# A change to a kernel

A Trainium2 kernel in raw Bass. Each change is traced through the code before it is run; then its result is given, and at the end why.

## The inputs

From the reference program:

~~~python
D_MODEL = 1024
BATCH = 1
SEQ = 256
DEPTH = 2
HEAD_DIM = 64
N_HEADS_A = 4
N_HEADS_B = 4
N_HEADS_C = 4
N_HEADS_D = 4
WA = N_HEADS_A * HEAD_DIM
WB = N_HEADS_B * HEAD_DIM
WC = N_HEADS_C * HEAD_DIM
WD = N_HEADS_D * HEAD_DIM
MIX_WIDTH = WA + WB + WC + WD
DIFF_HALF = HEAD_DIM // 2
Q_BLOCK = 128
MOBA_BLOCK = 256
MOBA_TOPK = 3
DSA_Q_RANK = 128
DSA_KV_RANK = 128
IDX_HEADS = 4
IDX_DIM = 64
DSA_TOPK_MAX = 256
T5_BUCKETS = 32
T5_MAX_DIST = 128
N_BIAS_HEADS = N_HEADS_A + N_HEADS_B + N_HEADS_D
D_FF = 2816
CONV_WIDTH = 3
EPS = 1e-6
NEG = -1e30
SPLIT_SIZES = (WA, WA, WA,
               WB, WB, WB,
               WC, WC, WC, N_HEADS_C, WC,
               DSA_Q_RANK, DSA_KV_RANK, IDX_DIM, IDX_HEADS)
IN_COLS = sum(SPLIT_SIZES)
kernel_name = "hybrid_parallel_heads_diff_moba_fox_dsa_convffn"
_drawn_inputs = setup_inputs
def setup_inputs(seed: int = 0) -> dict:
    key = jax.random.key(seed)
    ks = jax.random.split(key, 20)
    f32 = jnp.float32
    def nrm(k, shape, scale):
        return jax.random.normal(k, shape, f32) * scale
    return {
        "x": nrm(ks[0], (BATCH, SEQ, D_MODEL), 1.0),
        "c": nrm(ks[1], (BATCH, D_MODEL), 1.0),
        "w_ada": nrm(ks[2], (DEPTH, D_MODEL, 6 * D_MODEL), D_MODEL ** -0.5),
        "b_ada": nrm(ks[3], (DEPTH, 6 * D_MODEL), 0.02),
        "norm1_gain": 1.0 + nrm(ks[4], (DEPTH, D_MODEL), 0.02),
        "w_in": nrm(ks[5], (DEPTH, D_MODEL, IN_COLS), D_MODEL ** -0.5),
        "f_bias": 2.0 + nrm(ks[6], (DEPTH, N_HEADS_C), 0.5),
        "diff_lambda": nrm(ks[7], (DEPTH, 4, DIFF_HALF), 0.1),
        "diff_subln_gain": 1.0 + nrm(ks[8], (DEPTH, HEAD_DIM), 0.02),
        "w_dq_up": nrm(ks[9], (DEPTH, DSA_Q_RANK, WD), DSA_Q_RANK ** -0.5),
        "w_didx_q": nrm(ks[10], (DEPTH, DSA_Q_RANK, IDX_HEADS * IDX_DIM), DSA_Q_RANK ** -0.5),
        "w_dkv_up": nrm(ks[11], (DEPTH, DSA_KV_RANK, 2 * WD), DSA_KV_RANK ** -0.5),
        "w_out": nrm(ks[12], (DEPTH, MIX_WIDTH, D_MODEL), MIX_WIDTH ** -0.5),
        "t5_table": nrm(ks[13], (T5_BUCKETS, N_BIAS_HEADS), 0.5),
        "norm2_gain": 1.0 + nrm(ks[14], (DEPTH, D_MODEL), 0.02),
        "w_ffn_up": nrm(ks[15], (DEPTH, D_MODEL, 2 * D_FF), D_MODEL ** -0.5),
        "ffn_conv_w": nrm(ks[16], (DEPTH, CONV_WIDTH, 2 * D_FF), CONV_WIDTH ** -0.5),
        "ffn_conv_b": nrm(ks[17], (DEPTH, 2 * D_FF), 0.02),
        "w_ffn_down": nrm(ks[18], (DEPTH, D_FF, D_MODEL), D_FF ** -0.5),
        "final_gain": 1.0 + nrm(ks[19], (D_MODEL,), 0.02),
    }
def setup_inputs(seed=0):
    import zlib
    import numpy as np
    out = dict(_drawn_inputs(seed))
    spreads = {}
    factors = {'norm1_gain': 4.199,
     'diff_lambda': 3.941,
     'diff_subln_gain': 7.942,
     'norm2_gain': 2.919,
     'ffn_conv_b': 3.515,
     'final_gain': 2.887}
    for name, (base, spread) in spreads.items():
        noise = np.random.default_rng([zlib.crc32(name.encode()), seed]).standard_normal(out[name].shape)
        drawn = base * np.exp(spread * noise) if base else spread * noise
        out[name] = __import__('jax').numpy.asarray(drawn.astype(out[name].dtype))
    for name, factor in factors.items():
        out[name] = (out[name] * factor).astype(out[name].dtype)
    return out
~~~

## The kernel

This version passes the check below. Parts that the changes do not touch are left out, as marked.

~~~python
import math
from contextlib import ExitStack
import concourse.bass as bass
import numpy as np
from concourse import mybir
F32 = mybir.dt.float32
F32R = mybir.dt.float32r
ACT = mybir.ActivationFunctionType
ALU = mybir.AluOpType
AX = mybir.AxisListType
P = 128
EPS = 1e-6
BIG = 1e30
TAKEN = -3e38
D_MODEL, SEQ, DEPTH, D_FF = 1024, 256, 2, 2816
HEAD, HALF, HEADS = 64, 32, 4
GROUP = HEADS * HEAD
KT = D_MODEL // P
TT = SEQ // P
UC = 256
# ... lines 21 to 23 left out
TOPK = min(256, SEQ // 4)
REPEAT = 32
C_FC = 9 * GROUP
IN_COLS = C_FC + HEADS + GROUP + 2 * P + HEAD + HEADS
TAIL = IN_COLS - C_FC
T_GC, T_LAT = HEADS, HEADS + GROUP
T_KIDX = T_LAT + 2 * P
T_WIDX = T_KIDX + HEAD
# ... lines 32 to 34 left out
NI = len(IN_UNITS)
NO = D_MODEL // UC
PER_LAYER = NI + NO + 3 * STEPS
RAW = 3
MAPS = [(0, h, c) for h in range(4) for c in range(2)] + [(g, h, 0) for g in (1, 3, 2) for h in range(4)]
TURNS = [0, 1, 3, 2]
OUT_K = [k for g in TURNS for k in (2 * g, 2 * g + 1)]
NM = len(MAPS)
# ... lines 43 to 48 stand in the diff
SCALE = [HALF ** -0.5, HEAD ** -0.5, HEAD ** -0.5, HEAD ** -0.5]
V_BADA, V_N1, V_N2, V_CB = 0, 48, 56, 64
V_W0, V_W1 = 128, 128 + 2 * FT
V_W2, V_FIN = 256, 256 + 2 * FT
VROWS = [64 + 2 * FT, 4 * FT, 2 * FT + KT]
def bucket_rows():
    y = np.arange(384)
    dist = SEQ - 1 - y
# ... lines 57 to 61 left out
    rows = np.zeros((BUCKETS + 1, 384), np.float32)
    rows[bucket, y] = dist >= 0
    rows[BUCKETS] = dist < 0
    return rows
# ... lines 66 to 84 left out
def direct_units():
    units = [("ada", 0, u) for first in range(0, SETUP_ADA, 2) for u in pair_units(0, first)]
    for l in range(DEPTH):
        for e in layer_schedule(l):
            if e[0] == "latents":
                units.append(("dsa", l, 0))
            elif e[0] == "pair":
# ... lines 92 to 96 left out
    return units
def layer_schedule(l):
    s = []
    pairs = [("pair", l, u) for u in range(PAIR_FROM[l], PAIR_TO, 2)]
    late = list(pairs)
    gap = GAP_PAIRS.get(2 * l, [])
    choose = [("choose", r) for r in range(TOPK // 8)]
# ... lines 104 to 120 stand in the diff
        s.extend(("probs", v) for v in scored)
        values(turned)
        turned = scored
        m = at[0]
        at[0] += 2
        scored = [m // 2] if MAPS[m][0] == 0 else [m - HEADS, m + 1 - HEADS]
# ... lines 127 to 133 stand in the diff
        s.append(choose.pop(0))
    def pair():
        s.append(late[0])
    def pair_turn():
        s.append(("pair_turn",) + late.pop(0)[1:])
    if l == 0:
        s += [("unit", 0, 6, KT), ("evac", 0), ("split_hi", 3), ("unit", 1, 6, KT), ("evac", 1), ("unit", 2, 6, KT),
              ("evac", 2), ("narrow", 0), ("split_lo", 3), ("latents_norm", 0), ("split_hi", 4), ("split_lo", 4),
              ("forget", 0), ("unit", 3, 0, KT), ("evac", 3), ("latents", 0), ("split_hi", 5), ("split_lo", 5)]
    else:
# ... lines 144 to 146 left out
        s += [("split_hi", 3), ("latents_norm", 0), ("split_lo", 3), ("unit", 2, 0, 4)]
        s += [("pair_turn",) + p for p in gap[0:1]]
        s += [("unit", 2, 4, KT), ("evac", 2), ("latents", 0)]
        s += [("pair_turn",) + p for p in gap[1:2]]
        s += [("split_hi", 4), ("split_lo", 4)]
        s += [("split_hi", 5), ("split_lo", 5), ("forget", 0)]
        s += [("unit", 3, 0, KT), ("evac", 3), ("latents_up", 0)]
    def first_half(i):
        s.append(("unit", i, 0, KT // 2))
    def second_half(i):
        s.extend([("unit", i, KT // 2, KT), ("evac", i)])
    if l:
        split(6)
    first_half(4)
    if l == 0:
        s.append(("latents_up", 0))
        split(6)
    second_half(4)
    s += [("index", 0), ("index", 1), ("forget_up", 0), ("index", 2), ("index", 3)]
    split(7)
    first_half(5)
    maps()
    second_half(5)
# ... lines 170 to 229 stand in the diff
    s.append(("split_hi", NI + 2))
    s += [("probs", m) for m in scored]
    s += [("unit", NI, 0, 2), ("turn", 1), ("split_lo", NI + 2)]
    values(turned)
    s += [("unit", NI + 1, 0, 2), ("turn", 2)]
    values(scored)
    pair()
    s += [("unit", NI, 2, 4), ("unit", NI + 1, 2, 4)]
    pair_turn()
    s += [("unit", NI, 4, 6), ("turn", 3), ("unit", NI + 1, 4, 6), ("unit", NI + 2, 0, 3)]
    assert not late and not choose and at[0] == NM
    for i, k0 in ((NI, 6), (NI + 1, 6), (NI + 2, 3), (NI + 3, 0)):
        s.append(("unit", i, k0, KT))
        if i + RAW < NI + NO + 2:
            s.append(("split_hi", i + RAW))
        s.append(("resid", i - NI))
        if i + RAW < NI + NO + 2:
            s.append(("split_lo", i + RAW))
    s.append(("mean", NO - 1))
    return s
def trunk(nc, x, c, w_ada, b_ada, norm1_gain, w_in, f_bias, diff_lambda, diff_subln_gain, w_dq_up,
# ... lines 251 to 253 left out
    DSLOTS = 4
# ... lines 255 to 257 left out
    with ExitStack() as ctx:
        def sb(name, shape, dt=F32):
            return ctx.enter_context(nc.sbuf_tensor(name, shape, dt))
        def sem(name):
            return ctx.enter_context(nc.semaphore(name))
        bank = [ctx.enter_context(nc.psum_tensor(f"bank{i}", [P, 512], F32)) for i in range(8)]
# ... lines 264 to 275 left out
        v_sb = sb("v_sb", [P, 4, TT, GROUP])
        tail = sb("tail", [P, TT, TAIL])
        bias = sb("bias", [P, 3 * HEADS, SEQ])
# ... lines 279 to 281 left out
        heads_out = sb("heads_out", [P, 4, TT, GROUP])
# ... lines 283 to 292 left out
        upto = sb("upto", [P, SEQ])
# ... lines 294 to 296 left out
        lam_ex = sb("lam_ex", [P, DEPTH * 2])
        nlam = sb("nlam", [P, DEPTH])
        gain64 = sb("gain64", [P, DEPTH, HEAD])
        fb = sb("fb", [P, DEPTH, HEADS])
        tab = sb("tab", [BUCKETS + 1, 3 * HEADS])
        lat_ss = sb("lat_ss", [P, 4])
        fz = sb("fz", [P, 4, TT * HEADS])
# ... lines 304 to 309 stand in the diff
        c_rows = sb("c_rows", [KT, P])
        pair = sb("pair", [P, TT, 4, HEAD])
        half = sb("half", [P, 8])
        nrm = sb("nrm", [P, TT * HEADS])
        score = sb("score", [P, 3, P])
        toeplitz = nc.dram_tensor("toeplitz", (3 * HEADS, REPEAT, 384), F32, kind="Internal").ap()
        soft = [work[:, 384 * i:384 * i + 384].rearrange("p (b k) -> p b k", b=3) for i in range(3)]
        probT = [work[:, 1152 + 384 * i:1536 + 384 * i].rearrange("p (b q) -> p b q", b=3) for i in range(3)]
        heads_flat = heads_out[:, :, :, :].rearrange("p g t n -> p (g t n)")
        relu = [heads_flat[:, 512 + 384 * i:896 + 384 * i].rearrange("p (b k) -> p b k", b=3) for i in range(2)]
        latT = heads_flat[:, 0:512].rearrange("p (w t) -> p w t", w=2)
        narrow = work[0:NARROW, 768:768 + SEQ]
        ki_twice = work[:, 1664:1920].rearrange("p (t a d) -> p t a d", t=TT, a=2)
        latn = work[:, 1152:1664].rearrange("p (t w d) -> p t w d", t=TT, w=2)
        lf_wide = v_sb[:, 1:3, :, :].rearrange("p g t n -> p (g t n)").rearrange("p (c q) -> p c q", c=TT * HEADS)
# ... lines 325 to 327 left out
        wide = work[:, 0:KT * SEQ].rearrange("p (k t) -> p k t", k=KT)
# ... lines 329 to 331 left out
        x_tok = heads_out[:, :, :, :].rearrange("p g t n -> p (g t n)").rearrange("p (t n) -> p t n", t=TT)
        rows_in = v_sb[:, 0:3, :, :].rearrange("p g t n -> p (g t n)")[:, 0:DEPTH * 384].rearrange(
            "p (l r n) -> p l r n", l=DEPTH, r=3)
        rstd = bank[7][:, SEQ:2 * SEQ]
        final = v_sb[:, :, :, :].rearrange("p g t n -> p (g t n)").rearrange("p (k t) -> p k t", k=KT)
# ... lines 337 to 360 left out
        unit_used = sem("unit_used")
# ... lines 362 to 373 left out
        first_half = sem("first_half")
# ... lines 375 to 381 left out
        in_read = sem("in_read")
# ... lines 383 to 400 left out
        own_ready = sem("own_ready")
        low_ready = sem("low_ready")
        exp_ready = sem("exp_ready")
        t_ready = sem("t_ready")
        pt_act = sem("pt_act")
        pt_dve = sem("pt_dve")
        pv_ready = sem("pv_ready")
# ... lines 408 to 413 stand in the diff
        up_ready = sem("up_ready")
        gate_exp = sem("gate_exp")
        finT_ready = sem("finT_ready")
        down_ready = sem("down_ready")
        sub_done = sem("sub_done")
        sub_ss = sem("sub_ss")
        sub_root = sem("sub_root")
        turn_hi = sem("turn_hi")
# ... lines 422 to 430 left out
        def unit_no(l, i):
            return PER_LAYER * l + i
# ... lines 433 to 457 left out
        def turn_into(n):
            s = slice(2 * TURNS[n], 2 * TURNS[n] + 2)
            return (mlp_hi[:, :, :], mlp_lo[:, :, :]) if n == 0 else (act_hi[:, s, :], act_lo[:, s, :])
# ... lines 461 to 473 left out
        for l in range(DEPTH):
            for e in schedules[l]:
                if e[0] == "pair":
# ... lines 477 to 485 left out
        multiplied_no = {k: n for n, k in enumerate(k for k in sum_no if k not in scaled_no)}
        product_no = {}
        for e in DIRECT:
            if e[0] == "dsa" or e[1:] not in sum_no:
                product_no[e] = len(product_no)
        SC = HEADS + NM
        turn_order = []
# ... lines 493 to 499 stand in the diff
        act_frees, dve_frees, freed_by = 0, 0, []
        for n, k in enumerate(turn_order):
            if k[0] == "turn":
                freed_by.append(("lo", k[1]))
            elif n % 2 == 0:
                act_frees += 1
                freed_by.append(("act", act_frees))
            else:
                dve_frees += 1
                freed_by.append(("dve", dve_frees))
        def wait_turned(eng, l, n, slack=0):
            kind, k = freed_by[n]
            if kind == "act":
                eng.wait_ge(pt_act, act_frees * l + k)
            elif kind == "dve":
                eng.wait_ge(pt_dve, dve_frees * l + k)
            else:
                eng.wait_ge(turn_lo, 4 * l + k + 1)
        block = ctx.enter_context(nc.Block())
        @block.sync
        def _(sp):
            def rows(t, first, src, n):
                sp.dma_start(rows_in[first:first + n, :, t, :], src.rearrange("l (r n) -> r l n", n=P)).then_inc(
                    rows_sem[min(t, 1)], 16)
            def load_direct(a):
# ... lines 525 to 527 left out
                slot = direct[a % DSLOTS]
# ... lines 529 to 532 left out
                else:
                    sp.dma_start(slot[:, 0:256], w_dq_up[l]).then_inc(direct_in[a % DSLOTS], 16)
                    sp.dma_start(slot[:, 256:512], w_didx_q[l]).then_inc(direct_in[a % DSLOTS], 16)
                    sp.dma_start(slot[:, 512:1024], w_dkv_up[l]).then_inc(direct_in[a % DSLOTS], 16)
            def load_unit(l, i):
# ... lines 538 to 541 left out
                if i < NI:
                    kind, g, width = IN_UNITS[i]
                    c0 = C_FC + g if kind == "tail" else 3 * GROUP * g + GROUP * "qkv".index(kind)
                    src = w_in[l].rearrange("(k p) n -> p k n", p=P)[:, :, c0:c0 + width]
                    dst = dst[:, 0:KT * width].rearrange("p (k n) -> p k n", k=KT)
                else:
                    src = w_out[l].rearrange("(k p) n -> p k n", p=P)[:, :, (i - NI) * UC:(i - NI + 1) * UC]
                    dst = dst[:, :].rearrange("p (k n) -> p k n", k=KT)
                sp.dma_start(dst, src).then_inc(raw_in[n % RAW], 16)
            def load_mlp(l, o, what, j):
# ... lines 552 to 554 left out
                if what == "down":
                    src = w_ffn_down[l, j * UC:(j + 1) * UC, :].rearrange("(f p) n -> p f n", p=P)
                    dst = dst[:, :].rearrange("p (f n) -> p f n", f=2)
                else:
                    c0 = j * UC + (D_FF if what == "value" else 0)
                    src = w_ffn_up[l].rearrange("(k p) n -> p k n", p=P)[:, :, c0:c0 + UC]
                    dst = dst[:, :].rearrange("p (k n) -> p k n", k=KT)
                sp.dma_start(dst, src).then_inc(raw_in[n % RAW], 16)
            def load_bias():
                sp.wait_ge(toep_out, 16)
                for q in range(0, P, REPEAT):
                    sp.dma_start(bias[q:q + REPEAT, :, :],
                                 bass.AP(tensor=toeplitz.tensor, offset=P - 1 - q,
                                         ap=[[384 - 1, REPEAT], [384 * REPEAT, 3 * HEADS], [1, SEQ]])).then_inc(
# ... lines 569 to 636 left out
        def _(pool):
# ... lines 638 to 647 left out
            nc.gpsimd.affine_select(out=upto[:, :], in_=upto[:, :], compare_op=ALU.is_ge, fill=0.0, base=0,
                                    pattern=[[1, SEQ]], channel_multiplier=-1).then_inc(consts, 1)
            def ada_sum(l, u):
# ... lines 651 to 654 left out
                else:
                    pool.wait_ge(direct_in[a % DSLOTS], direct_value(a))
                    nc.gpsimd.tensor_tensor(w[:, :].rearrange("p (k n) -> p k n", k=KT),
                                            w[:, :].rearrange("p (k n) -> p k n", k=KT),
                                            cond[:, :, 0:1].to_broadcast([P, KT, UC]), ALU.mult).then_inc(pool_scaled, 1)
# ... lines 660 to 726 left out
        def _(pe):
# ... lines 728 to 828 left out
            def last_out_unit(l):
# ... lines 830 to 833 left out
                for b, c in ((3, 0), (4, 1)):
# ... lines 835 to 837 left out
                    mm.then_inc(unit_used if c else first_half, 1)
# ... lines 839 to 887 left out
            def scores(l, first):
                for part in range(2):
                    for m in (first, first + 1):
# ... lines 891 to 893 left out
                        elif part == 0:
                            pe.wait_ge(low_ready, 2 * (NM * l + m - 2) + 2)
                        if part == 0 and g < 3:
                            pe.wait_ge(in_read, NI * l + 3 * g + 5)
# ... lines 898 to 905 left out
            for l in range(DEPTH):
# ... lines 907 to 909 left out
                for e in schedules[l]:
                    st, i = e[0], e[1]
                    if st == "unit":
                        if 2 <= i < NI + 2 and (l, i) != (0, 2):
                            pe.wait_ge(in_read, NI * l + i - 1)
                        elif i >= NI + 2:
                            pe.wait_ge(low_ready, 2 * NM * (l + 1))
# ... lines 917 to 922 left out
                        if e[3] == KT:
                            mm.then_inc(unit_used, 1)
# ... lines 925 to 931 left out
                    elif st == "narrow":
                        pe.wait_ge(in_read, NI * l + 1)
# ... lines 934 to 963 left out
                    elif st == "index":
                        pe.wait_ge(up_read, 4 * l + 4)
                        for h in (i,):
# ... lines 967 to 969 left out
                            r = slice((h % 2) * HEAD, (h % 2) * HEAD + HEAD)
# ... lines 971 to 974 left out
                    elif st == "forget_up":
# ... lines 976 to 984 left out
                        for h in range(HEADS):
                            b = bank[4 + h // 2][:, (h % 2) * SEQ:(h % 2 + 1) * SEQ]
# ... lines 987 to 990 left out
                    elif st == "scores":
                        scores(l, i)
                    elif st == "probs":
                        n = turn_no[("probs", i)]
                        if n >= 2:
                            wait_turned(pe, l, n - 2)
                        else:
# ... lines 998 to 1003 stand in the diff
                            mm = pe.transpose(bank[4 + n % 2][:, b * P:(b + 1) * P], soft[first_map(i) % 3][:, b, :],
                                              ident[:, :])
                        mm.then_inc(t_ready, 1)
                    elif st == "values":
                        g, h, comp = MAPS[first_map(i)]
                        slot, quad = i % 4, i // 4
                        wait_turned(pe, l, turn_no[("probs", i)])
                        if slot == 0 and quad > 0:
                            pe.wait_ge(o_read, 4 * l + quad)
                        if g < 3:
                            pe.wait_ge(in_read, NI * l + 3 * g + 6)
                        pt = probT[i % 3]
                        o = bank[6][:, :].rearrange("p (t s d) -> p t s d", t=TT, s=4)
                        v = v_sb[:, g, :, h * HEAD:(h + 1) * HEAD]
                        pe.matmul(o[:, 0, slot, :], pt[:, 0, :], v[:, 0, :], start=True, stop=True)
# ... lines 1019 to 1028 stand in the diff
                                                  heads_out[:, TURNS[i], t, w * P:(w + 1) * P], ident[:, :])
                        mm.then_inc(t_ready, 1)
                def up_first():
                    for which, k0, k1 in [(which, k, k + 1) for k in range(KT // 2) for which in range(2)] + [
                            (0, KT // 2, KT), (1, KT // 2, KT)]:
                        mm = unit_product(l, NI + NO + which, bank[which], None if which else KT * (norm + 1), k0, k1)
                        if k1 == KT:
                            mm.then_inc(unit_used, 1)
                def up(j, which):
                    pe.wait_ge(conv_read, 2 * (STEPS * l + j - 1) + which + 1)
                    unit_product(l, NI + NO + 3 * j - 1 + which, bank[which]).then_inc(unit_used, 1)
                def down_product(j):
                    o = 3 * j + 4 if j < STEPS - 1 else 3 * STEPS - 1
                    n = unit_no(l, NI + NO + o)
# ... lines 1043 to 1046 left out
                    for ct in range(KT):
                        if j == 0 and ct == 4:
                            pe.wait_ge(mod_ready, turned[0])
                        for f in range(2):
                            s = slice(ct * P, (ct + 1) * P)
# ... lines 1052 to 1055 left out
                    mm.then_inc(unit_used, 1)
# ... lines 1057 to 1079 left out
        def _(act):
            def split_hi(n, width=UC):
                wait_raw(act, n)
                if n >= RAW:
                    act.wait_ge(unit_used, n - RAW + 1)
                nc.scalar.activation(w_hi[n % RAW][:, 0:KT * width], raw[n % RAW][:, 0:KT * width],
                                     ACT.Copy).then_inc(hi_done, 1)
# ... lines 1087 to 1092 left out
            def take_rows(l, u):
# ... lines 1094 to 1096 left out
                nc.scalar.activation(ada_row[:, :], pair_bank(l, u)[:, :], ACT.Copy).then_inc(ada_rows, 1)
            def ada_scale(l, u):
# ... lines 1099 to 1101 left out
                for k in range(KT):
                    ins = nc.scalar.activation(w[:, k * UC:(k + 1) * UC], w[:, k * UC:(k + 1) * UC], ACT.Identity,
                                               scale=cond[:, k, 0:1])
                ins.then_inc(ada_scaled, 1)
# ... lines 1106 to 1116 left out
            nc.scalar.activation(vec[:, :, 0:VROWS[0]], bank[1][:, 0:DEPTH * P].rearrange(
                "p (l r) -> p l r", l=DEPTH)[:, :, 0:VROWS[0]], ACT.Copy).then_inc(vec_in, 1)
# ... lines 1119 to 1123 left out
            for l in range(DEPTH):
                for t in (1, 2):
                    n, c0 = vector_rows(l, t), P * (2 * l + t - 1)
                    nc.scalar.activation(vec[:, l, P * t:P * t + n], bank[0][:, c0:c0 + n], ACT.Copy).then_inc(vec_in, 1)
# ... lines 1128 to 1131 left out
            nc.scalar.activation(diag[:, :], bank[4][0:3 * HEADS, 0:384], ACT.Copy, scale=-1.0).then_inc(diag_ready, 1)
# ... lines 1133 to 1137 left out
            for l in range(DEPTH):
# ... lines 1139 to 1142 left out
                for e in schedules[l]:
# ... lines 1144 to 1146 left out
                    elif st == "narrow":
                        act.wait_ge(narrow_turned, l + 1)
                        nc.scalar.activation(tail[:, :, TAIL - NARROW:TAIL], bank[6][:, 0:TT * NARROW].rearrange(
                            "p (t n) -> p t n", t=TT), ACT.Copy).then_inc(narrow_read, 1)
                    elif st == "pair" or (st == "pair_turn" and tuple(e[1:]) in GAP_BANK):
                        take_rows(e[1], e[2])
                    elif st == "evac":
                        kind, g, width = IN_UNITS[i]
                        act.wait_ge(unit_used, unit_no(l, i) + 1)
                        src = unit_bank(l, i)[:, 0:2 * width].rearrange("p (t n) -> p t n", t=2)
                        if width < P:
                            nc.scalar.activation(narrow, bank[i % 2][0:width, 0:SEQ], ACT.Copy).then_inc(in_read, 1)
                        elif kind == "tail":
                            nc.scalar.activation(tail[:, :, g:g + width], src, ACT.Copy).then_inc(in_read, 1)
                        elif kind == "v":
                            nc.scalar.activation(v_sb[:, g, :, :], src, ACT.Copy).then_inc(in_read, 1)
                        else:
                            nc.scalar.activation(qkT[:, g, "qk".index(kind), :, :], src, ACT.Copy,
                                                 scale=-SCALE[g] if kind == "q" else 1.0).then_inc(in_read, 1)
                    elif st == "latents_norm":
                        act.wait_ge(narrow_read, l + 1)
                        nc.scalar.activation(ki_twice, tail[:, :, T_KIDX:T_KIDX + HEAD].unsqueeze(2).to_broadcast(
                            [P, TT, 2, HEAD]), ACT.Copy).then_inc(ki_ready, 1)
                    elif st == "latents":
                        act.wait_ge(latT_ready, l + 1)
                        nc.scalar.activation(latT[:, :, :], bank[6][:, :].rearrange("p (w t) -> p w t", w=2),
                                             ACT.Copy).then_inc(latT_read, 1)
                        nc.scalar.activation(kiT[:, :], bank[4][:, 0:SEQ], ACT.Copy).then_inc(latT_read, 1)
                    elif st == "latents_up":
                        two = lambda b: bank[b][:, :].rearrange("p (t n) -> p t n", t=2)
                        act.wait_ge(up_ready, 3 * l + 1)
                        nc.scalar.activation(qkT[:, 3, 0, :, :], two(2), ACT.Copy, scale=-SCALE[3]).then_inc(up_read, 1)
                        act.wait_ge(up_ready, 3 * l + 2)
                        nc.scalar.activation(qiT[:, :, :], two(3), ACT.Copy,
                                             scale=HEAD ** -0.5 * HEADS ** -0.5).then_inc(up_read, 1)
                        act.wait_ge(up_ready, 3 * l + 3)
                        nc.scalar.activation(qkT[:, 3, 1, :, :], two(4), ACT.Copy).then_inc(up_read, 1)
                        wait_used(act, direct_at[("dsa", l, 0)])
                        nc.scalar.activation(v_sb[:, 3, :, :], two(5), ACT.Copy).then_inc(up_read, 1)
                    elif st == "forget":
                        act.wait_ge(fz_ready, 2 * l + 2)
                        nc.scalar.activation(fz[:, 1, :], fz[:, 1, :], ACT.Exp, scale=-1.0).then_inc(fe_ready, 1)
                        nc.scalar.activation(gate_c, gate_c, ACT.Tanh,
                                             scale=0.5).then_inc(gate_exp, 1)
# ... lines 1191 to 1199 left out
                    elif st == "forget_up":
                        act.wait_ge(cum_ready, 2 * l + 1)
                        nc.scalar.activation(ncq[:, :], bank[7][:, 128:128 + TT * HEADS], ACT.Copy,
                                             scale=-1.0).then_inc(ncq_ready, 1)
# ... lines 1204 to 1207 left out
                        for h in range(HEADS):
                            ck = bank[4 + h // 2][:, (h % 2) * SEQ:(h % 2 + 1) * SEQ]
                            nc.scalar.activation(own_bias[:, h, 0, :], ck[:, 0:P], ACT.Identity, bias=ncq[:, h:h + 1])
                            nc.scalar.activation(own_bias[:, h, 1:3, :], ck.rearrange("p (b k) -> p b k", b=2),
                                                 ACT.Identity, bias=ncq[:, HEADS + h:HEADS + h + 1]).then_inc(ck_ready, 1)
                    elif st == "softmax":
                        m = NM * l + i
                        dst = soft[i % 3]
                        for t, part in ((0, dst[:, 0, :]), (1, dst[:, 1:3, :])):
                            act.wait_ge(low_ready, 2 * m + t + 1)
                            nc.scalar.activation(part, part, ACT.Exp, bias=low[:, i % 3, t:t + 1], scale=-1.0,
                                                 accum_out=rsum[:, sum_slot(i)[0], t, sum_slot(i)[1]:sum_slot(i)[1] + 1]).then_inc(
                                exp_ready, 1)
                    elif st == "probs":
                        n = turn_no[("probs", i)]
                        if n % 2 == 0:
                            act.wait_ge(t_ready, NT * l + n + 1)
                            if i >= 3:
# ... lines 1226 to 1231 stand in the diff
                        if i:
                            act.wait_ge(unit_used, unit_no(l, NI))
                        nc.scalar.activation(turn_into(i)[0],
                                             bank[4 + n % 2][:, :].rearrange("p (w t) -> p w t", w=2),
                                             ACT.Copy).then_inc(turn_hi, 1)
                    elif st == "resid":
                        square(2 * l + 1, 2 * i)
                        square(2 * l + 1, 2 * i + 1)
                first = unit_no(l, NI + NO)
                modulated(2 * l + 1, l, 3 * KT)
                take_rows(*GAP_PAIRS[2 * l + 1][0])
                def last_tap(j, which):
                    o = which if j == 0 else 3 * j - 1 + which
                    act.wait_ge(unit_used, first + o + 1)
                    if j > 0:
                        act.wait_ge(prod_done, STEPS * l + j)
                    for f in range(2):
                        ch = which * FT + 2 * j + f
                        nc.scalar.activation(conv[:, which, f, :], bank[which][:, f * SEQ:(f + 1) * SEQ], ACT.Identity,
                                             scale=vec[:, l, V_W2 + ch:V_W2 + ch + 1],
                                             bias=vec[:, l, V_CB + ch:V_CB + ch + 1]).then_inc(tap_ready, 1)
                for j in range(STEPS):
                    if j < STEPS - 1:
                        split_hi(first + 3 * j + 2)
# ... lines 1256 to 1258 left out
                    split_hi(first + (3 * j + 3 if j < STEPS - 1 else 3 * STEPS - 1))
# ... lines 1260 to 1265 left out
                    if j > 0:
                        act.wait_ge(unit_used, first + 3 * j + 2)
                    nc.scalar.activation(mlp_hi[:, :, :], prod, ACT.Copy).then_inc(mlp_hi_ready, 1)
# ... lines 1269 to 1276 left out
            for q in range(2):
                act.wait_ge(finT_ready, 2 * q + 2)
                nc.scalar.activation(x_tok[:, 1, 512 * q:512 * q + 512], bank[2 * q + 1][:, :], ACT.Identity,
                                     scale=root[:, 1:2]).then_inc(out_part[1], 1)
        @block.vector
        def _(dve):
            count = [0]
            def own(ins):
                count[0] += 1
                ins.then_inc(dve_own, 1)
                dve.wait_ge(dve_own, count[0])
            def split_lo(n, width=UC):
# ... lines 1289 to 1295 left out
            def modulated(n, l, which, k0=0, k1=KT):
# ... lines 1297 to 1303 left out
                for k in range(k0, k1):
                    nc.vector.scalar_tensor_tensor(wide[:, k, :], xT[:, k, :], amp[:, which, k:k + 1], rstd,
                                                   ALU.mult, ALU.mult).then_inc(scaled, 1)
# ... lines 1307 to 1309 left out
            def residual(l, gate, kt, src):
                nc.vector.scalar_tensor_tensor(xT[:, kt, :], src, mod[:, l, gate * KT + kt:gate * KT + kt + 1],
                                               xT[:, kt, :], ALU.mult, ALU.add).then_inc(x_new, 1)
# ... lines 1313 to 1321 left out
            def first_mod(c):
                dve.wait_ge(ada_turned, 2 * c + 2)
                two = lambda v: v.rearrange("p (h k) -> p h k", h=2)[:, :, 2 * c:2 * c + 2]
# ... lines 1325 to 1328 left out
                nc.vector.tensor_tensor(two(mod[:, 0, 0:2 * KT]), two(mod[:, 0, 0:2 * KT]),
                                        two(vec[:, 0, V_BADA:V_BADA + 2 * KT]), ALU.add).then_inc(mod_done, 1)
# ... lines 1331 to 1370 left out
            for l in range(DEPTH):
# ... lines 1372 to 1376 left out
                for e in schedules[l]:
# ... lines 1378 to 1382 left out
                    elif st == "latents_norm":
                        dve.wait_ge(in_read, NI * l + 2)
                        dve.wait_ge(narrow_read, l + 1)
                        for t in range(TT):
                            for w in range(2):
                                src = tail[:, t, T_LAT + w * P:T_LAT + (w + 1) * P]
# ... lines 1389 to 1395 left out
                        nc.vector.reciprocal(lat_ss[:, :], lat_ss[:, :]).then_inc(lat_inv, 1)
# ... lines 1397 to 1402 left out
                    elif st == "forget":
                        dve.wait_ge(in_read, NI * l + 3)
                        own(nc.vector.tensor_tensor(fz[:, 0, :].rearrange("p (t h) -> p t h", t=TT), tail[:, :, 0:HEADS],
                                                    fb[:, l, :].unsqueeze(1).to_broadcast([P, TT, HEADS]), ALU.add))
                        nc.vector.scalar_tensor_tensor(fz[:, 1, :], fz[:, 0, :], -1.0, fz[:, 0, :], ALU.mult, ALU.max).then_inc(fz_ready, 1)
# ... lines 1408 to 1412 left out
                    elif st == "index":
                        for h in (i,):
# ... lines 1415 to 1417 left out
                            for t, b in ((0, slice(0, 1)), (1, slice(1, 3))):
                                w = tail[:, t, T_WIDX + h:T_WIDX + h + 1]
                                if h == 0:
                                    nc.vector.tensor_scalar(score[:, b, :], relu[0][:, b, :], w, None,
                                                            ALU.mult).then_inc(idx_acc, 1)
                                else:
                                    nc.vector.scalar_tensor_tensor(score[:, b, :], relu[h % 2][:, b, :], w,
                                                                   score[:, b, :], ALU.mult, ALU.add).then_inc(idx_acc, 1)
                    elif st == "choose":
                        if i == 0:
                            dve.wait_ge(score_masked, l + 1)
                        for b in (slice(0, 1), slice(1, 3)):
                            part = score[:, b, :].rearrange("p b k -> p (b k)")
                            own(nc.vector.max(top8[:, :], part))
                            own(nc.vector.match_replace(part, top8[:, :], part, TAKEN))
                        if i == TOPK // 8 - 1:
                            nc.vector.tensor_scalar(score[:, :, :], score[:, :, :], TAKEN / 2, BIG, ALU.is_gt,
                                                    ALU.mult).then_inc(chosen, 1)
                    elif st == "softmax":
# ... lines 1437 to 1447 left out
                        if i >= 3:
                            was_g, was_h, was_comp = MAPS[i - 3]
                            if was_comp:
                                dve.wait_ge(mixed, HEADS * l + was_h + 1)
                            else:
                                v = was_h if was_g == 0 else i - 3 - HEADS
                                dve.wait_ge(t_ready, NT * l + turn_no[("probs", v)] + 1)
                        s = bank[2 + i % 2][:, 0:384].rearrange("p (b k) -> p b k", b=3)
                        nc.vector.tensor_tensor_reduce(soft[i % 3][:, 0, :], s[:, 0, :], biases[0], 1.0, 3e38, ALU.add,
                                                       ALU.min, low[:, i % 3, 0:1]).then_inc(low_ready, 1)
                        nc.vector.tensor_tensor_reduce(soft[i % 3][:, 1:3, :], s[:, 1:3, :], biases[1], 1.0, 3e38,
                                                       ALU.add, ALU.min, low[:, i % 3, 1:2]).then_inc(low_ready, 1)
                    elif st == "probs":
                        n = turn_no[("probs", i)]
                        if n % 2:
                            dve.wait_ge(t_ready, NT * l + n + 1)
                            if i >= 3:
# ... lines 1465 to 1470 stand in the diff
                        dve.wait_ge(exp_ready, 2 * (NM * l + m + 1) + 2)
                        own(nc.vector.reciprocal(ratio[:, :], rsum[:, 1, :, i]))
                        own(nc.vector.scalar_tensor_tensor(ratio[:, :], ratio[:, :], nlam[:, l:l + 1], rsum[:, 0, :, i],
                                                           ALU.mult, ALU.mult))
                        nc.vector.scalar_tensor_tensor(into[:, 0, :], other[:, 0, :], ratio[:, 0:1], into[:, 0, :],
                                                       ALU.mult, ALU.add)
                        nc.vector.scalar_tensor_tensor(into[:, 1:3, :], other[:, 1:3, :], ratio[:, 1:2], into[:, 1:3, :],
                                                       ALU.mult, ALU.add).then_inc(mixed, 1)
                    elif st == "heads":
                        own(nc.vector.reciprocal(rinv[:, :, :], rsum[:, i % 2, :, :]))
                        dve.wait_ge(pv_ready, NV * l + 4 * i + 4)
                        o = bank[6][:, :].rearrange("p (t s d) -> p t s d", t=TT, s=4)
                        r = rinv[:, :, :].unsqueeze(3).to_broadcast([P, TT, 4, HEAD])
                        g = MAPS[first_map(4 * i)][0]
                        nc.vector.tensor_tensor(heads_out[:, g, :, :].rearrange("p t (s d) -> p t s d", s=4), o, r,
                                                ALU.mult).then_inc(o_read, 1)
                        if g == 0:
                            dve.wait_ge(o_read, 4 * l + i + 1)
                        elif g == 2:
# ... lines 1490 to 1498 stand in the diff
                        own(nc.vector.tensor_tensor(sq, a_heads, a_heads, ALU.mult))
                        own(nc.vector.tensor_reduce(nrm[:, :], sq, AX.X, ALU.add))
                        own(nc.vector.tensor_scalar(nrm[:, :], nrm[:, :], 1.0 / HEAD, EPS, ALU.mult, ALU.add))
                        nc.vector.reciprocal(nrm[:, :], nrm[:, :]).then_inc(sub_ss, 1)
                    elif st == "subln_end":
                        dve.wait_ge(sub_root, l + 1)
                        a_heads = heads_out[:, 0, :, :].rearrange("p t (h d) -> p (t h) d", h=HEADS)
                        own(nc.vector.tensor_tensor(a_heads, a_heads, nrm[:, :].unsqueeze(2).to_broadcast(
                            [P, TT * HEADS, HEAD]), ALU.mult))
# ... lines 1508 to 1518 stand in the diff
                            wait_mod(NA * l + PAIR_TO)
                            amplitudes(l, 1)
                        if i == NO - 1:
                            dve.wait_ge(first_half, l + 1)
                            residual(l, 2, 2 * i, out_part_of(2 * i))
                        dve.wait_ge(unit_used, unit_no(l, NI + i) + 1)
                        if i < NO - 1:
                            residual(l, 2, 2 * i, out_part_of(2 * i))
                        residual(l, 2, 2 * i + 1, out_part_of(2 * i + 1))
                first = unit_no(l, NI + NO)
                take_mean(2 * l + 1)
                modulated(2 * l + 1, l, 1)
                def taps(j, which):
                    dve.wait_ge(tap_ready, 4 * (STEPS * l + j) + 2 * which + 2)
                    for tap, lag in ((V_W1, 1), (V_W0, 2)):
                        for f in range(2):
                            ch = which * FT + 2 * j + f
                            dst = conv[:, which, f, lag:SEQ]
                            ins = nc.vector.scalar_tensor_tensor(
                                dst, bank[which][:, f * SEQ:(f + 1) * SEQ - lag], vec[:, l, tap + ch:tap + ch + 1], dst,
                                ALU.mult, ALU.add)
                            if lag == 1:
                                ins.then_inc(dve_own, 1)
# ... lines 1542 to 1544 left out
                    ins.then_inc(conv_read, 1)
                for j in range(STEPS):
# ... lines 1547 to 1557 left out
                    nc.vector.tensor_tensor(prod, silu, conv[:, 1, :, :], ALU.mult).then_inc(prod_done, 1)
# ... lines 1559 to 1568 left out
                for k in range(KT):
                    if k < KT - 1:
                        dve.wait_ge(down_ready, 4 * l + (1, 1, 2, 2, 3, 3, 4)[k])
                    else:
                        dve.wait_ge(unit_used, unit_no(l + 1, 0))
                    residual(l, 5, k, down_part(k))
                    if l + 1 == DEPTH:
                        dve.wait_ge(x_new, KT * 2 * DEPTH + k + 1)
                        nc.vector.tensor_scalar(final[:, k, :], xT[:, k, :], vec[:, 0, V_FIN + k:V_FIN + k + 1], None,
                                                ALU.mult).then_inc(fin_ready, 1)
# ... lines 1579 to 1582 left out
            for q in range(2):
                dve.wait_ge(finT_ready, 2 * q + 1)
                nc.vector.tensor_scalar(x_tok[:, 0, 512 * q:512 * q + 512], bank[2 * q][:, :], root[:, 0:1], None,
                                        ALU.mult).then_inc(out_part[0], 1)
def kernel(**inputs):
# ... lines 1588 to 1595 left out
    args = [nc.dram_tensor(n, a.shape, mybir.dt.from_np(a.dtype), kind="ExternalInput").ap() for n, a in arrays.items()]
    args.append(nc.dram_tensor("out_0", (1, SEQ, D_MODEL), F32, kind="ExternalOutput").ap())
# ... lines 1598 to 1600 left out
~~~

## The check

Each version is built for the chip and then run in the instruction-level simulator with its race detector on. The run must end, and the outputs must be finite and agree with the reference within bounds. A version can fail by a data race, a semaphore race, a deadlock, NaN or inf, wrong values, a read of memory that it has not written, or a refusal by the build. The simulator fills memory that was never written with NaN and refuses most reads of bytes that still belong to an earlier tile.

## Change 1, to the kernel above

~~~diff
--- before.py
+++ after.py
@@ -43,6 +43,9 @@
 NV = 4 * HEADS
 def first_map(v):
     return 2 * v if v < HEADS else v + HEADS
+SIDE = (1, 2)
+def side_batch(v):
+    return v // 4 in SIDE
 def sum_slot(m):
     g, h, comp = MAPS[m]
     return (comp if g == 0 else (m - HEADS) // HEADS % 2, h)
@@ -104,17 +107,22 @@
     scored, turned, unmixed = [], [], []
     at = [0]
     def values(vs):
+        if vs and side_batch(vs[0]):
+            s.append(("values_side", vs[0]))
+            if vs[0] % 4 == 2:
+                s.append(("side", vs[0] // 4))
+            if vs[0] == 4:
+                s.append(("subln_end", 0))
+            return
         for v in vs:
             s.append(("values", v))
             if v % 4 == 3:
                 s.append(("heads", v // 4))
             if v == 3:
                 s.append(("subln", 0))
-            if v == 5:
-                s.append(("subln_end", 0))
     def mix():
         if unmixed:
-            s.append(("mix", unmixed.pop()))
+            s.append(unmixed.pop())
     def maps():
         nonlocal scored, turned
         mix()
@@ -127,7 +135,9 @@
         s.append(("scores", m))
         s.extend([("softmax", m), ("softmax", m + 1)])
         if MAPS[m][0] == 0:
-            unmixed.append(m // 2)
+            unmixed.append(("mix", m // 2))
+        elif side_batch(scored[0]):
+            unmixed.append(("even", scored[0]))
     def split(i):
         s.extend([("split_hi", i), ("split_lo", i)])
     def choice():
@@ -170,60 +180,63 @@
     s.append(("split_hi", 8))
     mix()
     s.append(("split_lo", 8))
-    choice()
     first_half(6)
     maps()
+    pair()
     choice()
+    mix()
     second_half(6)
-    if l == 0:
-        pair()
+    pair_turn()
+    choice()
     s.append(("split_hi", 9))
+    maps()
     mix()
     s.append(("split_lo", 9))
     choice()
     first_half(7)
+    maps()
+    pair()
+    mix()
+    choice()
+    second_half(7)
+    pair_turn()
+    s.append(("split_hi", 10))
+    maps()
+    s.append(("split_lo", 10))
+    mix()
+    choice()
+    first_half(8)
+    if l == 0:
+        pair()
+    choice()
+    second_half(8)
     if l == 0:
         pair_turn()
+    s.append(("split_hi", 11))
     maps()
-    choice()
-    second_half(7)
-    pair()
-    s.append(("split_hi", 10))
-    mix()
-    s.append(("split_lo", 10))
-    choice()
-    first_half(8)
-    pair_turn()
-    maps()
+    s.append(("split_lo", 11))
     mix()
     choice()
     choice()
-    second_half(8)
-    s.append(("split_hi", 11))
-    maps()
+    first_half(9)
     pair()
-    s.append(("split_lo", 11))
-    choice()
-    first_half(9)
+    second_half(9)
     pair_turn()
-    maps()
-    second_half(9)
     s.append(("split_hi", NI))
     maps()
-    pair()
     s.append(("split_lo", NI))
+    mix()
     first_half(10)
-    pair_turn()
+    if l == 0:
+        pair()
     maps()
     second_half(10)
     if l == 0:
-        pair()
+        pair_turn()
     s.append(("split_hi", NI + 1))
     maps()
     s.append(("split_lo", NI + 1))
     first_half(11)
-    if l == 0:
-        pair_turn()
     maps()
     s.append(("turn", 0))
     second_half(11)
@@ -304,6 +317,7 @@
         ncq = sb("ncq", [P, TT * HEADS])
         low = sb("low", [P, 3, 2])
         ratio = sb("ratio", [P, TT])
+        even = sb("even", [P, TT, 2])
         rsum = sb("rsum", [P, 2, TT, 4])
         rinv = sb("rinv", [P, TT, 4])
         top8 = sb("top8", [P, 8])
@@ -408,6 +422,10 @@
         o_read = sem("o_read")
         group_ready = sem("group_ready")
         mixed = sem("mixed")
+        even_ready = sem("even_ready")
+        evened_dve = sem("evened_dve")
+        evened_act = sem("evened_act")
+        side_ready = sem("side_ready")
         idx_acc = sem("idx_acc")
         lat_inv = sem("lat_inv")
         ki_ready = sem("ki_ready")
@@ -493,7 +511,7 @@
         for st, i in [e[:2] for e in schedules[0]]:
             if st == "probs":
                 turn_order.append(("probs", i))
-            elif st == "turn":
+            elif st == "turn" and i not in SIDE:
                 turn_order += [("turn", i, 0)]
         NT = len(turn_order)
         turn_no = {k: n for n, k in enumerate(turn_order)}
@@ -998,6 +1016,9 @@
                             pe.wait_ge(ck_ready, HEADS * (l + 1))
                         if i < HEADS:
                             pe.wait_ge(mixed, HEADS * l + i + 1)
+                        elif side_batch(i):
+                            pe.wait_ge(evened_dve, 4 * l + i // 2 - 1)
+                            pe.wait_ge(evened_act, 4 * l + i // 2 - 1)
                         else:
                             pe.wait_ge(exp_ready, 2 * (NM * l + first_map(i)) + 2)
                         for b in range(3):
@@ -1019,10 +1040,25 @@
                         pe.matmul(o[:, 1, slot, :], pt[:, 1, :], v[:, 0, :], start=True, stop=False)
                         pe.matmul(o[:, 1, slot, :], pt[:, 2, :], v[:, 1, :], start=False, stop=True).then_inc(
                             pv_ready, 1)
-                    elif st == "turn":
+                    elif st == "values_side":
+                        g, h, _ = MAPS[first_map(i)]
+                        for v in (i, i + 1):
+                            wait_turned(pe, l, turn_no[("probs", v)])
+                        if i % 4 == 0:
+                            pe.wait_ge(o_read, 4 * l + i // 4)
+                        if g < 3:
+                            pe.wait_ge(in_read, NI * l + 3 * g + 6)
+                        o = bank[6][:, h // 2 * SEQ:h // 2 * SEQ + SEQ]
+                        two = [(slice(HEAD * a, HEAD * a + HEAD), probT[(i + a) % 3], v_sb[:, g, :, (h + a) * HEAD:(h + a + 1) * HEAD])
+                               for a in range(2)]
+                        for rows, pt, v in two:
+                            pe.matmul(o[rows, :], v[:, 0, :], pt[:, 0:2, :].rearrange("p b q -> p (b q)"), start=True, stop=False)
+                        for rows, pt, v in two:
+                            pe.matmul(o[rows, P:2 * P], v[:, 1, :], pt[:, 2, :], start=False, stop=True).then_inc(pv_ready, 1)
+                    elif st == "turn" and i not in SIDE:
                         n = turn_no[("turn", i, 0)]
                         wait_turned(pe, l, n - 2)
-                        pe.wait_ge(group_ready, 4 * l + i + 1)
+                        pe.wait_ge(group_ready, 2 * l + (2 if i else 1))
                         for w in range(2):
                             for t in range(TT):
                                 mm = pe.transpose(bank[4 + n % 2][:, w * SEQ + t * P:w * SEQ + (t + 1) * P],
@@ -1226,6 +1262,21 @@
                                 act.wait_ge(pv_ready, NV * l + i - 2)
                             nc.scalar.activation(probT[i % 3], bank[4][:, 0:384].rearrange("p (b q) -> p b q", b=3),
                                                  ACT.Copy).then_inc(pt_act, 1)
+                    elif st == "even":
+                        act.wait_ge(even_ready, 4 * l + i // 2 - 1)
+                        for a in range(2):
+                            part = soft[(first_map(i) + a) % 3][:, 1:3, :]
+                            ins = nc.scalar.activation(part, part, ACT.Identity, scale=even[:, 1, a:a + 1])
+                        ins.then_inc(evened_act, 1)
+                    elif st == "side":
+                        act.wait_ge(pv_ready, NV * l + 4 * i + 4)
+                        g = MAPS[first_map(4 * i)][0]
+                        nc.scalar.activation(heads_out[:, g, :, :].rearrange("p t n -> p (t n)"), bank[6][:, :],
+                                             ACT.Copy).then_inc(o_read, 1)
+                    elif st == "turn" and i in SIDE:
+                        act.wait_ge(o_read, 4 * l + i + 1)
+                        act.wait_ge(unit_used, unit_no(l, NI))
+                        nc.scalar.activation(turn_into(i)[0], heads_out[:, TURNS[i], :, :], ACT.Copy).then_inc(turn_hi, 1)
                     elif st == "turn":
                         n = turn_no[("turn", i, 0)]
                         act.wait_ge(t_ready, NT * l + n + 1)
@@ -1465,6 +1516,18 @@
                                 dve.wait_ge(pv_ready, NV * l + i - 2)
                             nc.vector.tensor_copy(probT[i % 3], bank[5][:, 0:384].rearrange("p (b q) -> p b q", b=3)).then_inc(
                                 pt_dve, 1)
+                    elif st == "even":
+                        m = first_map(i)
+                        slot, h = sum_slot(m)
+                        dve.wait_ge(exp_ready, 2 * (NM * l + m + 1) + 2)
+                        if 4 * l + i // 2 > 2:
+                            dve.wait_ge(evened_act, 4 * l + i // 2 - 2)
+                        nc.vector.reciprocal(even[:, :, :], rsum[:, slot, :, h:h + 2]).then_inc(even_ready, 1)
+                        dve.wait_ge(even_ready, 4 * l + i // 2 - 1)
+                        for a in range(2):
+                            part = soft[(m + a) % 3][:, 0, :]
+                            ins = nc.vector.tensor_scalar(part, part, even[:, 0, a:a + 1], None, ALU.mult)
+                        ins.then_inc(evened_dve, 1)
                     elif st == "mix":
                         m = 2 * i
                         into, other = soft[m % 3], soft[(m + 1) % 3]
@@ -1490,9 +1553,6 @@
                             dve.wait_ge(o_read, 4 * l + i + 1)
                             nc.vector.tensor_tensor(heads_out[:, 2, :, :], heads_out[:, 2, :, :], gate_c,
                                                     ALU.mult).then_inc(group_ready, 1)
-                        else:
-                            dve.wait_ge(o_read, 4 * l + i + 1)
-                            nc.vector.tensor_copy(rinv[:, 0, 0:1], rinv[:, 0, 0:1]).then_inc(group_ready, 1)
                     elif st == "subln":
                         a_heads = heads_out[:, 0, :, :].rearrange("p t (h d) -> p (t h) d", h=HEADS)
                         sq = pair[:, :, :, :].rearrange("p t s d -> p (t s) d")
@@ -1508,11 +1568,10 @@
                         nc.vector.tensor_tensor(a_heads, a_heads, gain64[:, l, :].unsqueeze(1).to_broadcast(
                             [P, TT * HEADS, HEAD]), ALU.mult).then_inc(group_ready, 1)
                     elif st == "turn":
-                        n = turn_no[("turn", i, 0)]
                         dve.wait_ge(turn_hi, 4 * l + i + 1)
-                        nc.vector.tensor_tensor(turn_into(i)[1],
-                                                bank[4 + n % 2][:, :].rearrange("p (w t) -> p w t", w=2),
-                                                turn_into(i)[0].bitcast(F32),
+                        src = heads_out[:, TURNS[i], :, :] if i in SIDE else bank[4 + turn_no[("turn", i, 0)] % 2][:, :].rearrange(
+                            "p (w t) -> p w t", w=2)
+                        nc.vector.tensor_tensor(turn_into(i)[1], src, turn_into(i)[0].bitcast(F32),
                                                 ALU.subtract).then_inc(turn_lo, 1)
                     elif st == "resid":
                         if i == 0:
~~~

### Trace

1. Hunks in diff order.
- Helpers: `SIDE = (1, 2)`; `side_batch(v)` holds for v 4..11.
- Schedule: `values` emits `values_side` per pair, then `side`; `subln_end` moves to v=4; `unmixed` also carries `("even", v)`; maps, pairs and choices are reordered.
- New buffer `even` [P,2,2]; new semaphores `even_ready`, `evened_dve`, `evened_act`, `side_ready`.
- `turn_order` loses turns 1 and 2.
- PE: `probs` waits on the evened semaphores; `values_side` writes bank 6 transposed; `turn` waits on a two-per-layer `group_ready`.
- ACT: `even`, `side`, and a side `turn`.
- DVE: `even`; the `heads` else-branch goes; `turn` takes its source from `heads_out` for sides.

2. Are all schedule items still emitted? `maps` calls 0..9 sit before second_half(5), after first_half(6), after split_hi 9, after first_half(7), after split_hi 10, after split_hi 11, after split_hi NI, after first_half(10), after split_hi NI+1, and after first_half(11). Ten calls give `at[0]` = 20 = NM. Choices: 1+1+1+1+2+2 = 8 = 64//8, all before call 6, whose m=12 is the first g=3 map. In this region layer 0 has 5 pair/turn couples before and 5 after the change, layer 1 has 3 and 3, and they strictly alternate. The assert holds as before.

3. Do units meet their operands? Call 4 (m=8, g=1) waits `in_read` NI*l+8, so evac of unit 7, which precedes it. Call 8 (m=16, g=2) needs unit 10, whose second half precedes it. `values_side` 4 in call 6 needs unit 8, placed before call 5. `split_hi` 9, 10, 11, NI and NI+1 each follow the second half of the unit three earlier, so `unit_used` n-RAW+1 is reachable.

4. Sum slots. `sum_slot(8)` = ((8-4)//4 % 2) = 1, map 12 gives 0, map 16 gives 1. Does map 12 destroy group 0's sums before `heads` 0? `heads` 0 is in call 5; map 12's DVE softmax comes in call 6, and ACT waits on its `low_ready`. Map 8 overwrites slot 1 in call 4, after mix 3 at the head of that call. Map 16 in call 8 follows even 4 and 6. Each old reader comes first.

5. `even` for i=4,6,8,10: target 4l+i//2-1 = 1,2,3,4, then 5..8. DVE waits `exp_ready` 2*(NM*l+m+1)+2, both maps finished. `reciprocal(even, rsum[:, slot, :, h:h+2])` has shapes [P,2,2] on both sides. The DVE scalar reads wait on `even_ready`, which closes the same-engine read-after-write the Trainium skill (VectorE: DVE Perf Modes) calls unsafe. ACT's in-place scaling follows the same semaphore, and transitively its own Exp.

6. Can ACT still be reading `even` when DVE rewrites it? i=6, l=0: waits `evened_act` 1. i=4, l=1: 6 > 2, waits 4, the last of layer 0. Only i=4, l=0 skips, with no earlier reader. DVE's own earlier reads finish through `evened_dve`, then PE's `t_ready`, which softmax 11 waits for (was map 8, v=4). Block 0 uses `even[:, 0]`, blocks 1:3 use `even[:, 1]`, matching t. ACT and DVE touch disjoint blocks. PE waits for both: probs 4,5 at 1, probs 10,11 at 4. `mix()` at the head of `maps` always emits `even` before its probs.

7. Bank 6 product. `v[:, 0, :]` [128 keys,64] stationary against `pt[:, 0:2]` flattened to 256 gives [64,256]; `v[:, 1]` with `pt[:, 2]` adds into columns 128:256. That equals the old block sums, transposed. Does the second head's start=True spoil the first head's accumulation? The skill's PSUM page gives a zero region of bank × written quadrants: rows 0:64 are quadrants 0,1 and rows 64:128 are 2,3, so not. Pair h=2 clears bits over columns 0:256 as well, but those sums are complete and data stays. Output start partition 64 is a legal column tile. Columns 0:128 get no stop=True; that page says last_mm acts as 0x0, so the chip's data does not depend on it.

8. Counts. `values_side` increments `pv_ready` twice, so after 4..7 it is 16l+8 and `side` 1 waits for 8. `side` 2 waits 12. `o_read` order: heads 0 on DVE, side 1, side 2 on ACT, heads 3 on DVE. Each producer requires PE work gated on the previous count (i=4 waits 4l+1, i=8 4l+2, values 12 4l+3), so no mixed increments.

9. Deadlock through paired values? Call 6: DVE probs 7 waits `pv_ready` 5, from `values_side` 4, which needs turned 4 and 5 and `o_read` 4l+1, all earlier. Of the turn waits, PE's probs 7 has only n=5. Call 7: probs 9 waits 7, from `values_side` 6, needing turned 6,7. Call 9: probs 13 waits 11, from `values_side` 10. Tail: ACT probs 15 waits 13, from values 12, needing turned 12 and `o_read` 4l+3, which ACT's `side` 2 supplied in call 9. ACT turn 1 follows, and PE does not need it before values 12. No cycle.

10. Turn numbering. Order: probs 0..13, turn 0 (14), probs 14 (15), probs 15 (16), turn 3 (17). NT=18, still even. Turn 3 uses bank 5 and waits for n=15, DVE's evacuation of that bank. Bank 4's last read, by ACT for n=16, precedes ACT's later turns, and hence `turn_hi`/`turn_lo`. `t_ready` gets 18 per layer. `group_ready` increments are subln_end and the gated heads 3: 2l+1 and 2l+2, as waited.

11. Removed waits: the `heads` else-branch and PE turns 1,2. Their replacement on ACT waits `o_read` 4l+i+1 and `unit_used` unit_no(l, NI). Layout: `side` stores flat h//2*256+q on partition 64*(h%2)+d, exactly [w, t] with 128 channels on partitions, what `turn_into` takes. DVE's subtract follows `turn_hi`. `relu` aliases group 1: its last reads come before choose, long before `side` 1; the next layer's relu write comes after PE has consumed turned groups. The deciding relu and out-unit wait lines are left out.

12. Does `subln_end` at v=4 come too early? `subln` is in call 5, `subln_end` in call 6, with `sub_root` waited. Turn 0 comes after call 9.

13. Space: `even` is 16 bytes per partition and four semaphores are added; growth is small and totals are not printed. Operands: ACT scale as [P,1], DVE [P,1] scalar, one PSUM input at most; legal.

14. Weighing: no printed line shows a failure. The riskiest new access is the pair of interleaved accumulations in bank 6, closed by disjoint quadrants and by `o_read` before reuse. Residual risk lies in the omitted pair-bank and direct-slot waits under the moved `pair` entries, and in the group without a stop. The forecast is a pass.

Verdict before the run: it passes the check (chance of passing: 82 in 100).

### Result

The version passed the check.

## Why change 1 passed

A near version deadlocked:

~~~text
DeadlockException: Deadlock detected!
simulate(): machine quiescent with 31 timeline(s) still parked — deadlock:
  core 0 I-148: parked on SemWait { wait: SyncWait { sync_type: semaphore, id: 132, ant_name: Some("direct_used"), wait_mode: sem_ge_imm, wait_value: Some(20), wait_reg: None }, receive_overhead_ns: 0 }
  core 0 I-1627: parked on SemWait { wait: SyncWait { sync_type: semaphore, id: 152, ant_name: Some("in_read"), wait_mode: sem_ge_imm, wait_value: Some(15), wait_reg: None }, receive_overhead_ns: 29 }
[cut]
~~~

From that version to this one:

~~~diff
--- before.py
+++ after.py
@@ -1047,5 +1047,6 @@
                         if i % 4 == 0:
                             pe.wait_ge(o_read, 4 * l + i // 4)
-                        pe.wait_ge(in_read, NI * l + 3 * g + 6)
+                        if g < 3:
+                            pe.wait_ge(in_read, NI * l + 3 * g + 6)
                         o = bank[6][:, h // 2 * SEQ:h // 2 * SEQ + SEQ]
                         two = [(slice(HEAD * a, HEAD * a + HEAD), probT[(i + a) % 3], v_sb[:, g, :, (h + a) * HEAD:(h + a + 1) * HEAD])
~~~

The easiest place to break was the PE's new `values_side` branch, which runs for groups 1 and 3. `MAPS[first_map(8)]` is map 12, so g = 3. The near version waited there for `NI * l + 3 * g + 6`, which is 15 in layer 0. `in_read` rises once per `evac`, and units 0 to 11 give 12 in layer 0. The missing three can come only from layer 1's evacuations, which need the PE to move on.

The message shows I-1627 parked on `in_read` at 15. That this is `values_side` 8 is likely, since the message prints only the instruction id. The `direct_used` wait at 20 and the other parked timelines are likely consequences.

This version puts `if g < 3:` before the wait. Group 1 still waits for 9, the evacuation of unit 8. Group 3's values do not come from an input unit: ACT writes `v_sb[:, 3, :, :]` in `latents_up`, as the last of four `up_read` increments. The PE has already passed `pe.wait_ge(up_read, 4 * l + 4)` in `index`, so dropping the wait leaves no race. The old `values` branch carries the same guard. The deciding rule comes from the code: a wait needs a value that its producers can reach before the waiting engine must move on.

On a chip. No chip run of this version is shown, and a pass in the simulator leaves that open.

The trace in hindsight. The forecast was right, but no step tested the guard that decides the near case. Step 3 covers `in_read` for maps 8 and 16 and for `values_side` 4. Steps 8 and 9 follow `pv_ready`, `o_read` and turn waits, and conclude "No cycle" without working out `values_side` 8, where g = 3.

Step 4 is false in "after mix 3 at the head of that call": `mix()` after call 3, following `pair()`, already pops mix 3 before call 4. The order it needed still holds. Step 6 makes the same slip in "`mix()` at the head of `maps` always emits `even`": the separate `mix()` calls after calls 4, 5 and 6 emit `even` 4, 6 and 8, and only `even` 10 comes from the head of a call. Each still precedes its probs. Step 2's summands for the choices are also off: after calls 1 to 5 the schedule emits 2, 1, 1, 2 and 2, though the total of 8 is right.

The result settles, for the simulator, the accumulation without `stop=True` on columns 0:128 and the moved pair entries. Step 11 rested partly on left-out relu and out-unit waits, and step 14 on left-out pair-bank and direct-slot waits.

To carry over. When a per-group branch is copied into a new one, work out each semaphore target for every group that reaches it, and compare it with the increments available before the waiting engine must move. If a group skips the wait, name the other wait that covers its data.
